# A change to a kernel

A Trainium2 kernel in raw Bass. Each change is traced through the code before it is run; then its result is given, and at the end why.

## The inputs

From the reference program:

~~~python
D_MODEL = 1024
BATCH = 1
SEQ = 512
DEPTH = 1
GRID_W = 64
CTX_LEN = 256
RET_HEADS = 8
RET_QK_DIM = 64
RET_V_DIM = 128
RET_QK_WIDTH = RET_HEADS * RET_QK_DIM
RET_V_WIDTH = RET_HEADS * RET_V_DIM
CHUNK = 128
ROPE_BASE = 10000.0
FOURIER_GROUPS = 4
FOURIER_GROUP_DIM = 128
FOURIER_WIDTH = FOURIER_GROUPS * FOURIER_GROUP_DIM
Q_OFF = 0
K_OFF = Q_OFF + RET_QK_WIDTH
V_OFF = K_OFF + RET_QK_WIDTH
G_OFF = V_OFF + RET_V_WIDTH
F_OFF = G_OFF + RET_V_WIDTH
IN_COLS = F_OFF + FOURIER_WIDTH
N_BRANCHES = 2
FFN_DIM = 2816
CONV_W = 3
N_MOD = 6
EPS = 1e-6
A_GROUPS = 8
A_WIDTH = 1024
A_GROUP_DIM = A_WIDTH // A_GROUPS
N_HEADS = 16
N_KV_HEADS = 4
HEAD_DIM = 64
B_WIDTH = N_HEADS * HEAD_DIM
KV_WIDTH = N_KV_HEADS * HEAD_DIM
WINDOW = 128
BLOCK = 128
N_EXPERTS = 16
CAPACITY_FACTOR = 2
D_EXPERT = 2048
OFF_U = 0
OFF_VA = OFF_U + A_WIDTH
OFF_Q = OFF_VA + A_WIDTH
OFF_K = OFF_Q + B_WIDTH
OFF_VB = OFF_K + KV_WIDTH
OFF_GATE = OFF_VB + KV_WIDTH
_drawn_inputs = setup_inputs
def setup_inputs(seed=0):
    out = dict(first_inputs(seed))
    for name, value in second_inputs(seed + 1).items():
        if name != "x":
            out[name + "_2"] = value
    return out
def setup_inputs(seed=0):
    import zlib
    import numpy as np
    out = dict(_drawn_inputs(seed))
    spreads = {}
    factors = {'b_mod': 4.787,
     'norm1_w': 4.223,
     'b_branch_gate': 8.0,
     'norm2_w': 3.28,
     'conv_b': 8.0,
     'ctx_2': 8.0,
     'c_ctx_2': 6.144,
     'b_ada_2': 5.752,
     'norm1_g_2': 8.0,
     'b_merge_gate_2': 8.0,
     'gmlp_ln_g_2': 8.0,
     'gmlp_ln_b_2': 8.0,
     'b_spatial_2': 8.0,
     'attn_sink_2': 8.0,
     'w_proj_b_2': 3.289,
     'norm2_g_2': 8.0}
    for name, (base, spread) in spreads.items():
        noise = np.random.default_rng([zlib.crc32(name.encode()), seed]).standard_normal(out[name].shape)
        drawn = base * np.exp(spread * noise) if base else spread * noise
        out[name] = __import__('jax').numpy.asarray(drawn.astype(out[name].dtype))
    for name, factor in factors.items():
        out[name] = (out[name] * factor).astype(out[name].dtype)
    return out
~~~

## The kernel

This version passes the check below. Parts that the changes do not touch are left out, as marked.

~~~python
from contextlib import ExitStack
import numpy as np
import concourse.bass as bass
from concourse import mybir
F32 = mybir.dt.float32
F32R = mybir.dt.float32r
ALU = mybir.AluOpType
ACT = mybir.ActivationFunctionType
AX = mybir.AxisListType
P = 128
D = 1024
KT = D // P
L = 512
TT = L // P
LC = 256
# ... lines 16 to 30 left out
NE, DE, CAP = 16, 2048, 64
PAIRS = NE // 2
FQ = DE // 512
# ... lines 34 to 37 left out
V3 = dict(w2=0, b=44)
V4 = V1
# ... lines 40 to 46 stand in the diff
MERGE = [(kind, part, nq) for kind in ("gate", "proj") for part in "ab" for nq in range(2)]
def window(i):
    n = i % TT
    b0, b1 = max(n - 1, 0), min(n + 2, TT)
    return i // TT, n, b0, b1, b1 - b0 + CT
# ... lines 52 to 57 left out
class Banks:
    def __init__(self):
        self.tiles, self.where, self.units = [], {}, []
    def add(self, name, by, width=1):
        if width == 2 and len(self.units) % 2:
            self.units.append(None)
        i = len(self.tiles)
        assert name not in self.where, name
        nth = sum(1 for t in self.tiles if t[1] == by) + 1
        self.tiles.append((name, by, len(self.units), nth, width))
        self.where[name] = i
        self.units += [i] * width
    def bank(self, name):
        return self.tiles[self.where[name]][2] % 8
# ... lines 72 to 81 left out
def plan_banks():
# ... lines 83 to 88 left out
    def norm(tag):
        b.add(tag, "A")
        b.add((tag, "wide"), "D")
# ... lines 92 to 127 left out
    for hh in range(2):
# ... lines 129 to 174 left out
    for hh in range(2):
# ... lines 176 to 191 left out
    for t in range(CT):
        b.add(("vc2", t), "A")
# ... lines 194 to 209 stand in the diff
            b.add(("ot", t, hh), "AD"[hh])
    return b
def build_two_blocks(nc, x, c, ctx, c_ctx, w_mod, b_mod, norm1_w, w_in, ret_decay_f, ret_decay_b,
# ... lines 213 to 220 left out
    with es:
        def sb(name, *shape):
            return es.enter_context(nc.sbuf_tensor(name, [P, *shape], F32))
# ... lines 224 to 228 left out
        hT, hT_r = two_types("hT", KT, L)
        arena, arena_r = two_types("arena", AW)
        xT = sb("xT", KT, L)
# ... lines 232 to 234 left out
        mod_cols, mod_cols2 = sb("mod_cols", 48, 2), sb("mod_cols2", 48, 2)
        scale_a = sb("scale_a", 3, KT)
        sc_pad = sb("sc_pad", KT, 32)
        small = sb("small", 160)
        ps = es.enter_context(nc.psum_tensor("ps", [P, 8 * 512], F32))
        def const(name):
            a, b = CONST[name]
            return cst[:, a:b]
        ident = const("ident")
        eps_col = small[:, 0:1]
        def at(off, *dims, rounded=False):
            n = int(np.prod(dims))
            assert off + n <= AW, (off, n)
            v = (arena_r if rounded else arena)[:, off:off + n]
            if len(dims) == 2:
                v = v.rearrange("p (a b) -> p a b", a=dims[0])
            if len(dims) == 3:
                v = v.rearrange("p (a b c) -> p a b c", a=dims[0], b=dims[1])
            if len(dims) == 4:
                v = v.rearrange("p (a b c d) -> p a b c d", a=dims[0], b=dims[1], c=dims[2])
            return v
        def slot(i, k):
# ... lines 257 to 269 stand in the diff
        def tile(name):
            w = banks.tiles[banks.where[name]][4]
            k = banks.bank(name)
            return ps[:, k * 512:k * 512 + 512 * w]
        filled = []
        def claim(pe, name):
            for by, count in banks.before(name):
                pe.wait_ge(FREED[by], count)
            return tile(name)
        def fill(name, last):
            assert banks.where[name] == len(filled), name
            filled.append(name)
            last.then_inc(S["tile_full"], 1)
        def wait_full(eng, name):
            eng.wait_ge(S["tile_full"], banks.where[name] + 1)
            return tile(name)
        evacuated = {"A": 0, "D": 0}
        def free(name, by, last):
            _, b, _, nth, _ = banks.tiles[banks.where[name]]
            evacuated[by] += 1
            assert b == by and nth == evacuated[by], name
            if last is None:
                nc.vector.sem_inc(FREED[by], 1)
            else:
                last.then_inc(FREED[by], 1)
        def wait_freed(eng, name):
            _, by, _, nth, _ = banks.tiles[banks.where[name]]
            eng.wait_ge(FREED[by], nth)
# ... lines 298 to 398 left out
        merged_low = {"m1": at(5120, KT, L, rounded=True), "m2": at(8192, KT, L, rounded=True)}
# ... lines 400 to 402 left out
        root, recip = small[:, 40:44], small[:, 44:48]
# ... lines 404 to 439 left out
        def act_high(k):
# ... lines 441 to 469 left out
                                                               for j in range(2)]
        prob_ts = [at(12800, 4 * PW), spare[:, 0:4 * PW]]
# ... lines 472 to 479 stand in the diff
        aff_t = at(15872, L)
        rank = at(16384, L)
        chosen = at(16896, L)
        aff = at(17408, TT, NE)
# ... lines 484 to 490 stand in the diff
        decay = small[:, 8:24]
        sink = small[:, 24:40]
        ea = small[:, 64:80]
        lg = small[:, 80:96]
        qcol = small[:, 96:108].rearrange("p (a b) -> p a b", a=3)
# ... lines 496 to 503 left out
        def _(sp):
# ... lines 505 to 518 left out
            for k, v in enumerate((ret_decay_f[0], ret_decay_b[0])):
                sp.dma_start(small[:, 8 + 8 * k:16 + 8 * k], v.partition_broadcast(P)).then_inc(S["bcast_in"], 16)
            sp.dma_start(small[:, 24:40], attn_sink_2[0].partition_broadcast(P)).then_inc(S["bcast_in"], 16)
            for n in range(NCH):
# ... lines 523 to 525 left out
                src = chunks[n]
# ... lines 527 to 537 left out
            def load(it, m):
                e, step = 2 * it + m % 2, m // 2 % STEPS
                if m < 4 * STEPS:
                    w = (w_exp_gate_2, w_exp_up_2)[m // (2 * STEPS)]
                    src = w[0, e, 256 * step:256 * step + 256, :].rearrange("(p r) n -> p (r n)", r=2)
                else:
                    src = w_exp_down_2[0, e, 512 * step:512 * step + 512, :].rearrange("(p r) n -> p (r n)", r=4)
# ... lines 545 to 562 left out
        def _(pe):
# ... lines 564 to 601 left out
            def turn(name, parts):
                t = claim(pe, name)
                for o, src in parts:
                    rows = src.shape[0]
                    last = pe.transpose(t[:, o:o + rows], src, ident[0:rows, 0:rows])
                fill(name, last)
            def norm_step(m, tag, width, k):
                t = claim(pe, tag) if k == 0 else tile(tag)
                pe.wait_ge(S["sq_ready"], KT * m + k + 1)
                for j in range(width // P):
                    last = pe.matmul(t[:, j:j + 1], squares(m)[:, k, j * P:(j + 1) * P], mean_ones[:, 0, 0:1],
                                     start=(k + j == 0), stop=(k == KT - 1 and j == width // P - 1))
                if k == KT - 1:
                    fill(tag, last)
            def norm(m, tag, width, between=None, k0=0):
                for k in range(k0, KT):
                    norm_step(m, tag, width, k)
                if between:
                    between()
                pe.wait_ge(S["recip_ready"], m + 1)
                t = claim(pe, (tag, "wide"))
                for j in range(width // P):
                    last = pe.matmul(t[:, j * P:(j + 1) * P], recip[:, j:j + 1].broadcast_to([P, P]), ident,
                                     start=True, stop=True)
                fill((tag, "wide"), last)
# ... lines 627 to 655 left out
            def merge(tag):
                ready = 0 if tag == "m1" else FG + KT
                for i, (kind, part, nq) in enumerate(MERGE):
# ... lines 659 to 662 left out
                    else:
# ... lines 664 to 667 left out
                        if nq == 0:
                            first_tiles(name, tiles, x, "branch_low", ready, kt)
                            ready += kt
                        else:
                            feature_tiles(name, tiles, x, kt=kt)
                    if tag == "m1":
# ... lines 674 to 679 stand in the diff
                first_tiles((tag, 0), [(tag, n) for n in range(4)], x, "merged_low", 0 if mtag == "m1" else KT)
# ... lines 681 to 689 stand in the diff
            turn("vecs", [(i * P, rows_v[0:r, i, :]) for i, r in enumerate((104, 88, 88, 104))])
            w = slot(landed(pe, "x"), TT)
            for k in range(KT):
                turn(("xT", k), [(t * P, w[:, t, k * P:(k + 1) * P]) for t in range(TT)])
# ... lines 694 to 808 left out
            norm(5, "nc2", LC, lambda: feature_tiles(("in2", 1), [("u", 4)], h_parts))
# ... lines 810 to 834 left out
            def att_scores(i, p):
                kv, n, b0, b1, nb = window(i)
# ... lines 837 to 852 left out
                for j in range(2):
                    for o, c in heads:
# ... lines 855 to 859 left out
                        k0, k1 = j * P, LC if whole else (j + 1) * P
# ... lines 861 to 884 left out
            def att_values(i):
                kv, n, b0, b1, nb = window(i)
# ... lines 887 to 900 left out
                pe.wait_ge(S["r_ready"], i + 1)
                for a in range(2):
                    for g in range(2):
# ... lines 904 to 907 left out
                        if a == 1:
                            last.then_inc(S["pv_full"], 1)
# ... lines 910 to 924 left out
                if i >= 2:
                    att_values(i - 2)
# ... lines 927 to 950 stand in the diff
                last = pe.transpose(a[0:NE, t * P:(t + 1) * P], aff[:, t, :], ident)
            fill("affT", last)
            pe.wait_ge(S["rank_ready"], 1)
            a = claim(pe, "slotT")
# ... lines 955 to 964 stand in the diff
                           16 * (loads + it * (PAIR_CHUNKS // SLOTS) + m // SLOTS + 1))
                return slots[m % SLOTS][:, :].rearrange("p (r n) -> p r n", r=rows)
# ... lines 967 to 982 stand in the diff
                    start, stop = j + r == 0, j == STEPS - 1 and r == 1
                    for n in range(FQ):
                        la = pe.matmul(bank(b0 + n)[0:64, :], xe[:, 2 * j + r, 0:64],
                                       wa[:, r, n * 512:(n + 1) * 512], start=start, stop=stop)
                        lb = pe.matmul(bank(b0 + n)[64:128, :], xe[:, 2 * j + r, 64:128],
# ... lines 988 to 992 left out
            def scatter(it, b0):
                pe.wait_ge(S["y_ready"], 2 * it + 2)
# ... lines 995 to 1014 stand in the diff
                        scatter(it - 1, 4)
                if it:
                    pe.wait_ge(S["x_added"], KT * it)
                for j in range(STEPS):
                    widen(it, j, 2 * STEPS, S["up_full"])
# ... lines 1020 to 1023 left out
                for j in range(STEPS):
                    pe.wait_ge(S["hmt_ready"], FQ * it + j + 1)
                    m = 4 * STEPS + 2 * j
                    wa, wb = expert_chunk(it, m, 4), expert_chunk(it, m + 1, 4)
                    for r in range(4):
                        for hh in range(2):
                            la = pe.matmul(bank(4 + hh)[0:64, :], hmid_t[:, 4 * j + r, 0:64],
                                           wa[:, r, hh * 512:(hh + 1) * 512],
                                           start=(j + r == 0), stop=(j == STEPS - 1 and r == 3))
                            lb = pe.matmul(bank(4 + hh)[64:128, :], hmid_t[:, 4 * j + r, 64:128],
                                           wb[:, r, hh * 512:(hh + 1) * 512],
# ... lines 1035 to 1044 stand in the diff
        @block.scalar
        def _(act_e):
            A = act_e.activation
            def copy_out(name, dst, func=ACT.Copy, width=512, **kw_):
                t = wait_full(act_e, name)[:, 0:width]
                free(name, "A", A(dst, t, func, **kw_))
            def norm_squares(m, tag, src, width, written=None, between=None):
                A(small[:, 4:5], eps_col, ACT.Sqrt)
                for k in range(KT):
                    if written:
                        written(k)
                    A(squares(m)[:, k, 0:width], src[:, k, 0:width], ACT.Square).then_inc(S["sq_ready"], 1)
                if m:
                    act_e.wait_ge(S["recip_ready"], m)
# ... lines 1059 to 1062 left out
            def norm_affine(m, dst, width, a, shift, high=None, nth=None):
                for k in range(KT + 1):
                    if k < KT:
                        act_e.wait_ge(S["scaled"], KT * m + k + 1)
                        A(dst[:, k, 0:width], dst[:, k, 0:width], ACT.Identity, bias=shift(k), scale=a(k)).then_inc(
                            S["h4_ready"] if m == 6 else S["h_plain"], 1)
                    if k and high:
                        round_h(nth, k - 1, high, dst)
            def round_h(nth, k, high, src):
                act_e.wait_ge(S["h_plain"], KT * nth + k + 1)
                A(high(k, 0, src.shape[2]), src[:, k, :], ACT.Copy).then_inc(S["h_rounded"], 1)
# ... lines 1074 to 1099 left out
            def merge_gates(tag, vi):
                for i, (kind, part, nq) in enumerate(MERGE):
                    prepare((tag, kind, part, nq))
                    if kind == "gate":
                        first = 8 if (tag == "m1") == (part == "a") else 0
# ... lines 1105 to 1165 left out
            def decayed_queries(j):
# ... lines 1167 to 1170 left out
                A(qdec[:, 1, :], tpos, ACT.Exp, scale=qcol[:, 1, j:j + 1],
                  bias=qcol[:, 2, j:j + 1]).then_inc(S["table_in"], 1)
# ... lines 1173 to 1226 left out
            for j in range(UPN):
                prepare(("up", j))
                for n in range(4):
# ... lines 1230 to 1233 left out
                    A(conv[:, n, :], t, ACT.Identity, bias=cols[:, 2, 44 + f:45 + f],
                      scale=cols[:, 1, 44 + f:45 + f]).then_inc(S["conv_mid"], 1)
# ... lines 1236 to 1290 left out
            def att_exp(i, p):
                kv, n, _, _, nb = window(i)
                act_e.wait_ge(S["nm_ready"], 2 * i + p + 1)
                for g in range(2):
# ... lines 1295 to 1304 left out
                    A(probs2[j % 6][:, 0:nb * P], ps[:, c:c + nb * P], ACT.Exp,
                      bias=neg_m[:, i % 2, r:r + 1], accum_out=den[:, i % 2, r:r + 1]).then_inc(S["exp_done"], 1)
            def att_sink(i):
                act_e.wait_ge(S["sink_arg"], i + 1)
                act_e.wait_ge(S["exp_done"], 4 * i + 4)
                A(sink_e[:, i % 2, :], sink_t[:, i % 2, :], ACT.Exp).then_inc(S["sink_exp"], 1)
            def att_keep(i, u):
                act_e.wait_ge(S["at_full"], sum(window(x)[4] for x in range(i)) + u + 1)
                A(prob_ts[i % 2][:, 512 * u:512 * u + 512], ps[:, (6 + u % 2) * 512:(7 + u % 2) * 512],
                  ACT.Copy).then_inc(S["at_kept_a"], 1)
# ... lines 1315 to 1334 left out
            act_e.wait_ge(S["pv_full"], 2 * UNITS)
            merge_gates("m2", 3)
# ... lines 1337 to 1355 stand in the diff
                for n in range(FQ):
                    if n < FQ - 1:
                        act_e.wait_ge(S["gate_full"], (FQ - 1) * it + n + 1)
                    else:
                        act_e.wait_ge(S["chunk_free"], free_before + 2 * STEPS)
                    A(hmid[:, n * 512:(n + 1) * 512], ps[:, n * 512:(n + 1) * 512], ACT.Silu).then_inc(
                        S["silu_done"], 1)
                for n in range(FQ):
                    act_e.wait_ge(S["hmt_full"], FQ * it + n + 1)
                    A(hmid_t[:, 4 * n:4 * n + 4, :].rearrange("p a b -> p (a b)"),
                      ps[:, n * 512:(n + 1) * 512], ACT.Copy).then_inc(S["hmt_ready"], 1)
# ... lines 1367 to 1369 left out
                for hh in range(2):
                    A(y_sb[:, hh * 512:(hh + 1) * 512], ps[:, (4 + hh) * 512:(5 + hh) * 512],
                      ACT.Copy).then_inc(S["y_ready"], 1)
            norm_squares(7, "nf2", xT, L, lambda k: act_e.wait_ge(S["x_added"], KT * (PAIRS - 1) + k + 1))
            act_e.wait_ge(S["recip_ready"], len(norm_tags))
# ... lines 1375 to 1377 left out
        def _(ve):
            chained = [0]
            def link(ins):
                chained[0] += 1
                ins.then_inc(S["dve_chain"], 1)
                ve.wait_ge(S["dve_chain"], chained[0])
            def wide(v, *shape):
                return v.broadcast_to(list(shape))
# ... lines 1386 to 1412 left out
            def norm_scale(m, tag, src, dst, width, weight=None, between=None, split_h=None):
                n = width // P
                wait_freed(ve, tag)
                if m:
                    wait_full(ve, (norm_tags[m - 1], "wide"))
                ve.reciprocal(recip[:, 0:n], root[:, 0:n]).then_inc(S["recip_ready"], 1)
                if between:
                    between()
                r = wait_full(ve, (tag, "wide"))[:, 0:width]
                for k in range(KT + 2):
                    if split_h and k >= 2:
                        low_h(split_h[0], k - 2, *split_h[1:], dst)
                    if k >= KT:
                        continue
                    if weight is None:
                        last = ve.tensor_tensor(dst[:, k, 0:width], src[:, k, 0:width], r, ALU.mult)
                    else:
                        last = ve.scalar_tensor_tensor(dst[:, k, 0:width], src[:, k, 0:width], weight(k),
                                                       r, ALU.mult, ALU.mult)
                    last.then_inc(S["scaled"], 1)
                ve.wait_ge(S["scaled"], KT * (m + 1))
                free((tag, "wide"), "D", None)
# ... lines 1435 to 1446 left out
                free(name, "D", ve.tensor_tensor(dst.rearrange("p (h e) -> p h e", e=DV), t,
                                                 wide(negmean[:, 4:8].unsqueeze(2), P, 4, DV), ALU.add))
# ... lines 1449 to 1452 left out
            def branch_rest(tag, p):
                done = (0 if tag == "m1" else FG + KT) + (branches[tag][0][1] if p else 0)
                for k in range(branches[tag][p][1]):
                    ve.wait_ge(S["branch_high"], done + k + 1)
                    ve.tensor_tensor(branch_lows[tag][p][:, k, :], branch_views[tag][p][:, k, :],
                                     (h_high, h_low)[p][:, k, :].bitcast(F32), ALU.subtract).then_inc(
# ... lines 1459 to 1472 left out
                        free(name, "D", ve.tensor_tensor(v, t, v, ALU.mult))
# ... lines 1474 to 1483 left out
            def residual(names, gate, cc, n0=0):
                for n, name in enumerate(names, n0):
                    t = wait_full(ve, name)
                    free(name, "D", ve.scalar_tensor_tensor(xT[:, n, :], t, cc[:, gate + n, 0:1], xT[:, n, :],
# ... lines 1488 to 1496 stand in the diff
            wait_full(ve, "vecs")
            for i, r in enumerate((104, 88, 88, 104)):
                last = ve.tensor_copy(cols[:, i, 0:r], tile("vecs")[:, i * P:i * P + r])
            free("vecs", "D", last)
            for k in range(1, KT, 2):
                free(("xT", k), "D", ve.tensor_copy(xT[:, k, :], wait_full(ve, ("xT", k))))
# ... lines 1503 to 1516 left out
            ve.tensor_scalar(lg, ea, -1.0, None, ALU.mult).then_inc(S["decay_ready"], 1)
# ... lines 1518 to 1522 left out
            ve.tensor_scalar(qcol[:, 2, :], qcol[:, 1, :], -float(L + 1), None, ALU.mult).then_inc(
# ... lines 1524 to 1546 left out
            free("S", "D", ve.tensor_copy(state[:, :, :, :].rearrange("p d j e -> p (d j e)"), t))
# ... lines 1548 to 1690 left out
            def att_out(i):
# ... lines 1692 to 1694 left out
                ve.wait_ge(S["pv_full"], 2 * (i + 1))
                link(ve.tensor_copy(v, t[:, 0, :, :]))
                ve.tensor_tensor(v, v, t[:, 1, :, :], ALU.mult).then_inc(S["pv_free"], 1)
# ... lines 1698 to 1706 left out
            for i in range(UNITS + 2):
# ... lines 1708 to 1718 left out
                    att_out(i - 2)
                if 6 <= i < 10:
# ... lines 1721 to 1735 stand in the diff
            ve.tensor_tensor(aff, aff, wide(rt_small[:, 4:8].unsqueeze(2), P, TT, NE), ALU.mult).then_inc(
                S["aff_ready"], 1)
            free("affT", "D", ve.tensor_copy(aff_t[0:NE, :], wait_full(ve, "affT")[0:NE, :]))
            wait_freed(ve, "affT")
            src = aff_t[0:NE, :]
            for i in range(CAP // 8):
                link(ve.max(top8[0:NE, :], src))
                link(ve.match_replace(out=rt_work[0:NE, :], in_to_replace=top8[0:NE, :], in_values=src,
                                      imm_value=-1.0))
# ... lines 1745 to 1768 stand in the diff
                    b = b0 + d % 4
                    ve.scalar_tensor_tensor(xT[:, d, :], ps[:, b * 512:(b + 1) * 512],
# ... lines 1771 to 1776 stand in the diff
                    if n < FQ - 1:
                        ve.wait_ge(S["up_full"], (FQ - 1) * it + n + 1)
                    else:
                        ve.wait_ge(S["chunk_free"], LOOP_FREE + it * PAIR_CHUNKS + 4 * STEPS)
# ... lines 1781 to 1793 stand in the diff
                free(("ot", t, 1), "D", ve.tensor_scalar(out_sb[:, t, 512:1024], wait_full(ve, ("ot", t, 1)),
                                                         recip[:, t:t + 1], None, ALU.mult))
        @block.gpsimd
        def _(po):
            po.memset(mean_ones[:, 0, :], 1.0 / D).then_inc(S["ones_ready"], 1)
            po.memset(mean_ones[:, 1, :], 1.0 / DV).then_inc(S["ones_ready"], 1)
            po.memset(eps_col, EPS).then_inc(S["ones_ready"], 1)
            po.memset(sc_pad[:, :, :], 0.0).then_inc(S["ones_ready"], 1)
            def rope_cosines(tag, i, g, cs, rawbuf, rcosbuf):
# ... lines 1803 to 1805 left out
                po.tensor_tensor(rcosbuf[:, i % 2, :], rawbuf[:, i % 2, :], cs[:, 0, :], ALU.mult).then_inc(
# ... lines 1807 to 1817 left out
            def table_argument(h):
# ... lines 1819 to 1822 left out
                po.tensor_scalar(tb, d, 0.0, ea[:, 8 + h:9 + h], ALU.min, ALU.mult).then_inc(S["pool_chain"], 1)
# ... lines 1824 to 1860 left out
            po.dma_start(sc_pad[:, :, 0:NE], w_router_2[0].rearrange("(k p) e -> p k e", p=P)).then_inc(
# ... lines 1862 to 1868 left out
            for g in range(NG):
                wait_freed(po, ("mix", g))
                wait_freed(po, ("u", g))
                po.tensor_tensor(ug[:, g, :], ug[:, g, :], mixed[:, g % 2, :], ALU.mult).then_inc(
# ... lines 1873 to 1877 left out
            for i in range(8):
                rope_cosines("q2", i, 8 + i, rope_cs2, raw2, rcos2)
# ... lines 1880 to 1893 stand in the diff
    f = np.float32
    c = np.zeros((P, NCONST), f)
    def put(name, v):
        a, b = CONST[name]
        c[:, a:b] = v
# ... lines 1899 to 1908 left out
    put("swap1", swap(32))
    put("swap2", swap(16))
    mask = np.zeros((P, 2, P), f)
# ... lines 1912 to 1924 stand in the diff
    a1 = np.concatenate([row[None] * inv[:, None], col[None] * inv[:, None]], 0)
    a1 = np.tile(a1, (4, 1)).astype(np.float64)
    a2 = np.concatenate([np.tile(row[None] * inv[:, None], (2, 1)), np.tile(col[None] * inv[:, None], (2, 1))], 0)
    a2 = np.tile(a2, (2, 1)).astype(np.float64)
# ... lines 1929 to 1959 left out
~~~

## The check

Each version is built for the chip and then run in the instruction-level simulator with its race detector on. The run must end, and the outputs must be finite and agree with the reference within bounds. A version can fail by a data race, a semaphore race, a deadlock, NaN or inf, wrong values, a read of memory that it has not written, or a refusal by the build. The simulator fills memory that was never written with NaN and refuses most reads of bytes that still belong to an earlier tile.

## Change 1, to the kernel above

~~~diff
--- before.py
+++ after.py
@@ -40,7 +40,7 @@
 CONST = {}
 _n = 0
 for _name, _w in (("ident", 128), ("swap1", 128), ("swap2", 128), ("mask", 256), ("iota", 64),
-                  ("age", 4), ("modsel", 2), ("routesel", NE)):
+                  ("age", 4), ("modsel", 2), ("slotcol", 1)):
     CONST[_name] = (_n, _n + _w)
     _n += _w
 NCONST = _n
@@ -194,16 +194,16 @@
     merge("m2")
     for n in range(KT):
         b.add(("out2", n), "D")
-    norm("n4")
-    b.add("routeT", "A")
+        if n == 3:
+            b.add("rbias", "D")
     b.add("router", "D")
+    b.add("n4", "A")
     for t in range(TT):
         for hh in range(2):
-            b.add(("ht", t, hh), "AD"[hh])
+            b.add(("ht", t, hh), "A")
+    b.add("perm", "A")
     b.add("affT", "D")
     b.add("slotT", "D")
-    for q in range(PAIRS):
-        b.add(("wt", q), "AD"[q % 2])
     b.add("nf2", "A")
     for t in range(TT):
         for hh in range(2):
@@ -257,13 +257,13 @@
             return slots[i % SLOTS][:, :].rearrange("p (k n) -> p k n", k=k)
         names = """landed0 landed1 landed2 landed3 landed4 landed5 chunk_free tile_full freed_a freed_d consts_in
             vecs_in bcast_in dve_chain pool_chain ones_ready silu_ready mods_ready high_ready low_ready
-            loads_turn wsel_half merged_high merged_low branch_high branch_low act_high act_low h_plain
+            loads_turn merged_high merged_low branch_high branch_low act_high act_low h_plain
             h_rounded h4_ready sq_ready recip_ready scaled h_ready rope_cos rope_in q_ready kw_ready
             decay_ready qdec_ready dist_in table_in table_arg table_exp table_ready o_square g_ready
             merged_ready conv_mid gelu_ready act_ready ln_ready ln_stats ln_root ya_ready exp_done
             kdup_ready mask_ready as_half as_full nm_ready sink_arg sink_exp at_full at_kept_a at_kept_d
-            r_ready pv_full pv_free row_ready aff_exp router_in aff_ready rank_ready sel_ready wsel_ready
-            xe_full xe_ready gate_full up_full silu_done hm_ready hmt_full hmt_ready y_ready sc_full x_added
+            r_ready pv_full pv_free row_ready aff_exp router_in router_w aff_ready rank_ready sel_ready wsel_full
+            wsel_ready xe_full xe_low xe_high gate_full up_full silu_done hm_ready hmt_full hmt_ready y_ready sc_full x_added
             stored decay_exp stage2_in""".split()
         S = {n: es.enter_context(nc.semaphore(n)) for n in names}
         FREED = {"A": S["freed_a"], "D": S["freed_d"]}
@@ -472,8 +472,8 @@
         mask_r = spare_r[:, 6 * PW:6 * PW + 2 * P].rearrange("p (m s) -> p m s", m=2)
         ident_r = at(17920, P, rounded=True)
         h2_tok = at(0, TT, D)
-        sel = at(4096, TT, D)
-        wsel_t = at(8192, PAIRS, L)
+        sels = [at(4096 + 512 * i, TT, P) for i in range(2)]
+        wsel_ts = [at(5120 + 512 * i, L) for i in range(2)]
         xe = at(12288, KT, P)
         y_sb = at(13312, D)
         rt_work = at(15360, L)
@@ -484,7 +484,9 @@
         rt_small = at(17472, 64)
         slot_of = at(17536, TT, NE)
         top8 = at(17600, 8)
-        wsel = hT[:, :, :].rearrange("p a b -> p (a b)").rearrange("p (t n) -> p t n", t=TT)
+        route_bias = rt_small[:, 16:32]
+        perm_cols = rt_small[:, 32:48].rearrange("p (v r j) -> p v r j", v=2, r=2)
+        slot_w = rt_small[:, 48:50]
         hmid = hT[:, 0:4, :].rearrange("p a b -> p (a b)")
         hmid_t = hT[:, 4:8, :].rearrange("p a b -> p (a b)").rearrange("p (k n) -> p k n", k=16)
         out_sb = at(0, TT, D)
@@ -674,6 +676,23 @@
                         mod_step("mod1", 4 + i, 4)
                 if tag == "m1":
                     mod_turn("mod1", 11)
+            def route_bias_tile():
+                pe.wait_ge(S["router_in"], 16)
+                t = claim(pe, "rbias")
+                for k in range(KT):
+                    last = pe.matmul(t[:, 0:NE], mod_cols2[:, 24 + k, 0:1].broadcast_to([P, P]), sc_pad[:, k, 0:NE],
+                                     start=(k == 0), stop=(k == KT - 1))
+                fill("rbias", last)
+            def route_step(k):
+                if k == 0:
+                    pe.wait_ge(S["router_w"], 1)
+                r = claim(pe, "router") if k == 0 else tile("router")
+                wait_freed(pe, ("out2", k))
+                for t in range(TT):
+                    last = pe.matmul(r[:, t * NE:(t + 1) * NE], xT[:, k, t * P:(t + 1) * P], sc_pad[:, k, NE:2 * NE],
+                                     start=(k + t == 0), stop=(k == KT - 1 and t == TT - 1))
+                if k == KT - 1:
+                    fill("router", last)
             def out_proj(tag, mtag, m, norm_tag):
                 low = merged_low[mtag]
                 x = (h_parts[0], lambda k, a, b: low[:, k, a:b])
@@ -681,9 +700,13 @@
                 if tag == "out1":
                     pe.wait_ge(S["silu_ready"], 4)
                     mod_step("mod2", 0, 0)
+                else:
+                    route_bias_tile()
                 for n in range(4, KT):
                     feature_tiles((tag, 1), [(tag, n)], x, c0=n % 4 * P)
                     for k in {4: (0, 1, 2), 5: (3,), 6: (4,), 7: (5,)}[n]:
+                        if tag == "out2":
+                            route_step(k)
                         norm_step(m, norm_tag, L, k)
             pe.wait_ge(S["consts_in"], 16)
             pe.wait_ge(S["vecs_in"], 16 * 18)
@@ -927,24 +950,19 @@
             pe.wait_ge(S["pv_free"], UNITS)
             merge("m2")
             out_proj("out2", "m2", 6, "n4")
-            norm(6, "n4", L, k0=6)
-            pe.wait_ge(S["router_in"], 16)
-            r = claim(pe, "routeT")
-            for k in range(KT):
-                g = 32 * (k % 4)
-                pe.wait_ge(S["h4_ready"], k + 1)
-                last = pe.matmul(r[g:g + 32, :], sc_pad[:, k, :], hT[:, k, :], start=(k < 4), stop=(k >= 4),
-                                 tile_position=(0, g))
-            fill("routeT", last)
-            r = claim(pe, "router")
-            wait_freed(pe, "routeT")
-            for t in range(TT):
-                last = pe.matmul(r[:, t * NE:(t + 1) * NE], rt_work[:, t * P:(t + 1) * P], const("routesel"),
-                                 start=True, stop=True)
-            fill("router", last)
+            for k in range(6, KT):
+                route_step(k)
+                norm_step(6, "n4", L, k)
             for t in range(TT):
                 for hh in range(2):
-                    turn(("ht", t, hh), [(k * P, hT[:, 4 * hh + k, t * P:(t + 1) * P]) for k in range(4)])
+                    turn(("ht", t, hh), [(k * P, xT[:, 4 * hh + k, t * P:(t + 1) * P]) for k in range(4)])
+            pe.wait_ge(S["mods_ready"], 3)
+            v = claim(pe, "perm")[:, 0:16].rearrange("p (v r j) -> p v r j", v=2, r=2)
+            for r in range(2):
+                for g in range(2):
+                    for i, src in enumerate((scale_a[:, 2, g:KT:2], mod_cols2[:, 24 + g:24 + KT:2, 0])):
+                        last = pe.matmul(v[64 * g:64 * g + 64, i, r, :], ident[:, r:P:2], src, start=True, stop=True)
+            fill("perm", last)
             pe.wait_ge(S["aff_ready"], 1)
             a = claim(pe, "affT")
             for t in range(TT):
@@ -955,10 +973,6 @@
             for t in range(TT):
                 last = pe.transpose(a[:, t * NE:(t + 1) * NE], rank[0:NE, t * P:(t + 1) * P], ident[0:NE, 0:NE])
             fill("slotT", last)
-            pe.wait_ge(S["wsel_ready"], TT - 2)
-            pe.wait_ge(S["wsel_half"], 2)
-            for q in range(PAIRS):
-                turn(("wt", q), [(t * P, wsel[:, t, q * P:(q + 1) * P]) for t in range(TT)])
             def expert_chunk(it, m, rows):
                 loads = sum(len(chunks[n]) for n in range(m % SLOTS, NCH, RAW)) if m % SLOTS < RAW else 0
                 pe.wait_ge(S[f"landed{m % SLOTS}"],
@@ -967,16 +981,21 @@
             def bank(b, n=1):
                 return ps[:, b * 512:(b + n) * 512]
             def gather(it):
+                pe.wait_ge(S["sel_ready"], it + 1)
                 for j in range(STEPS):
                     for r in range(2):
                         d = 2 * j + r
                         for t in range(TT):
                             last = pe.matmul(bank(6, 2)[:, d * P:(d + 1) * P],
                                              h2_tok[:, t, 256 * j + r:256 * j + 256:2],
-                                             sel[:, t, it * P:(it + 1) * P], start=(t == 0), stop=(t == TT - 1))
+                                             sels[it % 2][:, t, :], start=(t == 0), stop=(t == TT - 1))
                         if d % 4 == 3:
                             last.then_inc(S["xe_full"], 1)
             def widen(it, j, first, full):
+                if first == 0 and j == 0:
+                    pe.wait_ge(S["xe_low"], it + 1)
+                if first == 0 and j == 2:
+                    pe.wait_ge(S["xe_high"], it + 1)
                 wa, wb = expert_chunk(it, first + 2 * j, 2), expert_chunk(it, first + 2 * j + 1, 2)
                 b0 = 0 if first == 0 else 4
                 for r in range(2):
@@ -995,20 +1014,28 @@
                 for d in range(KT):
                     if d >= 4:
                         pe.wait_ge(S["x_added"], KT * it + d - 3)
-                    pe.matmul(bank(b0 + d % 4), y_sb[:, d * P:(d + 1) * P], wsel_t[:, it, :],
+                    pe.matmul(bank(b0 + d % 4), y_sb[:, d * P:(d + 1) * P], wsel_ts[it % 2],
                               start=True, stop=True).then_inc(S["sc_full"], 1)
+            def weigh(it):
+                pe.wait_ge(S["hmt_ready"], FQ * it + 2)
+                pe.matmul(bank(0), ident[0:NE, 2 * it:2 * it + 2].unsqueeze(2).broadcast_to([NE, 2, 64]),
+                          rank[0:NE, :], start=True, stop=True)
+                for t in range(TT):
+                    last = pe.matmul(bank(1)[:, 0:2], sels[it % 2][:, t, :], aff[:, t, 2 * it:2 * it + 2],
+                                     start=(t == 0), stop=(t == TT - 1))
+                last.then_inc(S["wsel_full"], 1)
             def turn_hidden(it, n):
                 pe.wait_ge(S["hm_ready"], FQ * it + n + 1)
                 for r in range(4):
                     last = pe.transpose(bank(n)[:, r * P:(r + 1) * P],
                                         hmid[:, n * 512 + r:(n + 1) * 512:4], ident)
                 last.then_inc(S["hmt_full"], 1)
-            wait_freed(pe, ("wt", PAIRS - 1))
-            wait_freed(pe, ("wt", PAIRS - 2))
-            pe.wait_ge(S["sel_ready"], TT)
+            wait_freed(pe, "perm")
+            wait_freed(pe, "slotT")
             gather(0)
             for it in range(PAIRS):
-                pe.wait_ge(S["xe_ready"], 2 * it + 2)
+                if it:
+                    pe.wait_ge(S["wsel_ready"], it)
                 for j in range(STEPS):
                     widen(it, j, 0, S["gate_full"])
                     if j == 0 and it:
@@ -1035,10 +1062,13 @@
                                            start=(j + r == 0), stop=(j == STEPS - 1 and r == 3))
                     la.then_inc(S["chunk_free"], 1)
                     lb.then_inc(S["chunk_free"], 1)
+                    if j == 1:
+                        weigh(it)
+            pe.wait_ge(S["wsel_ready"], PAIRS)
             scatter(PAIRS - 1, 0)
             for k in range(KT):
                 norm_step(7, "nf2", L, k)
-            pe.wait_ge(S["scaled"], 8 * KT)
+            pe.wait_ge(S["scaled"], 7 * KT)
             for t in range(TT):
                 for hh in range(2):
                     turn(("ot", t, hh), [(k * P, hT[:, 4 * hh + k, t * P:(t + 1) * P]) for k in range(4)])
@@ -1337,19 +1367,26 @@
             for nq in range(2):
                 prepare(("out2", nq))
             norm_squares(6, "n4", xT, L, lambda k: wait_freed(act_e, ("out2", k)))
-            norm_affine(6, hT, L, lambda k: scale_a[:, 2, k:k + 1], lambda k: mod_cols2[:, 24 + k, 0:1])
-            copy_out("routeT", rt_work)
+            A(small[:, 5:6], eps_col, ACT.Exp)
+            act_e.wait_ge(S["recip_ready"], 7)
+            def keep_tokens(t, hh):
+                copy_out(("ht", t, hh), h2_tok[:, t, 512 * hh:512 * hh + 512], scale=recip[:, t:t + 1])
+            keep_tokens(0, 0)
             act_e.wait_ge(S["row_ready"], 1)
             A(aff[:, :, :], aff[:, :, :], ACT.Exp).then_inc(S["aff_exp"], 1)
             for t in range(TT):
-                copy_out(("ht", t, 0), h2_tok[:, t, 0:512])
-            for q in range(0, PAIRS, 2):
-                copy_out(("wt", q), wsel_t[:, q, :])
+                for hh in range(2):
+                    if t + hh:
+                        keep_tokens(t, hh)
+            copy_out("perm", perm_cols.rearrange("p v r j -> p (v r j)"), width=16)
+            wait_freed(act_e, "perm")
             def keep_gathered(it):
-                for hh in range(2):
-                    act_e.wait_ge(S["xe_full"], 2 * it + hh + 1)
-                    A(xe[:, 4 * hh:4 * hh + 4, :].rearrange("p a b -> p (a b)"),
-                      ps[:, (6 + hh) * 512:(7 + hh) * 512], ACT.Copy).then_inc(S["xe_ready"], 1)
+                act_e.wait_ge(S["xe_full"], 2 * it + 1)
+                for d in range(4):
+                    j, r = divmod(d, 2)
+                    last = A(xe[:, d, :], ps[:, 6 * 512 + d * P:6 * 512 + (d + 1) * P], ACT.Identity,
+                             bias=perm_cols[:, 1, r, j:j + 1], scale=perm_cols[:, 0, r, j:j + 1])
+                last.then_inc(S["xe_low"], 1)
             keep_gathered(0)
             for it in range(PAIRS):
                 free_before = LOOP_FREE + it * PAIR_CHUNKS
@@ -1488,9 +1525,16 @@
                                                             ALU.mult, ALU.add))
             def projected(tag, cc):
                 prepare((tag, 0))
+                if tag == "out2":
+                    ve.wait_ge(S["router_in"], 16)
+                    ve.tensor_tensor(sc_pad[:, :, NE:2 * NE], sc_pad[:, :, 0:NE],
+                                     wide(scale_a[:, 2, :].unsqueeze(2), P, KT, NE), ALU.mult).then_inc(
+                                         S["router_w"], 1)
                 residual([(tag, n) for n in range(4)], 16, cc)
                 if tag == "out1":
                     prepare(("mod2", 0))
+                else:
+                    free("rbias", "D", ve.tensor_copy(route_bias, wait_full(ve, "rbias")[:, 0:NE]))
                 residual([(tag, 4)], 16, cc, 4)
                 prepare((tag, 1))
                 residual([(tag, n) for n in range(5, KT)], 16, cc, 5)
@@ -1721,15 +1765,18 @@
                     gate_low(i - 6)
             merged_tiles("m2")
             projected("out2", mod_cols2)
-            norm_scale(6, "n4", xT, hT, L)
+            wait_freed(ve, "n4")
+            wait_full(ve, ("nc2", "wide"))
+            ve.reciprocal(recip[:, 0:TT], root[:, 0:TT]).then_inc(S["recip_ready"], 1)
+            ve.wait_ge(S["recip_ready"], 7)
             r = wait_full(ve, "router")[:, 0:TT * NE].rearrange("p (t e) -> p t e", e=NE)
             top = rt_small[:, 0:TT]
-            link(ve.tensor_reduce(top, r, AX.X, ALU.max))
-            free("router", "D", ve.tensor_tensor(aff, r, wide(top.unsqueeze(2), P, TT, NE), ALU.subtract))
+            free("router", "D", ve.tensor_tensor(aff, r, wide(recip[:, 0:TT].unsqueeze(2), P, TT, NE), ALU.mult))
             wait_freed(ve, "router")
-            ve.sem_inc(S["row_ready"], 1)
-            for t in range(TT):
-                free(("ht", t, 1), "D", ve.tensor_copy(h2_tok[:, t, 512:1024], wait_full(ve, ("ht", t, 1))))
+            link(ve.tensor_tensor(aff, aff, wide(route_bias.unsqueeze(1), P, TT, NE), ALU.add))
+            link(ve.tensor_reduce(top, aff, AX.X, ALU.max))
+            ve.tensor_tensor(aff, aff, wide(top.unsqueeze(2), P, TT, NE), ALU.subtract).then_inc(
+                S["row_ready"], 1)
             ve.wait_ge(S["aff_exp"], 1)
             link(ve.tensor_reduce(rt_small[:, 4:8], aff, AX.X, ALU.add))
             link(ve.reciprocal(rt_small[:, 4:8], rt_small[:, 4:8]))
@@ -1745,24 +1792,40 @@
                 src = rt_work[0:NE, :]
             link(ve.tensor_tensor(chosen[0:NE, :], rt_work[0:NE, :], aff_t[0:NE, :], ALU.not_equal))
             link(ve.tensor_tensor_scan(rank[0:NE, :], chosen[0:NE, :], chosen[0:NE, :], 0.0, ALU.add, ALU.bypass))
-            link(ve.tensor_tensor(rank[0:NE, :], rank[0:NE, :], chosen[0:NE, :], ALU.mult))
-            ve.tensor_scalar(rank[0:NE, :], rank[0:NE, :], -1.0, None, ALU.add).then_inc(S["rank_ready"], 1)
+            ve.tensor_tensor(rank[0:NE, :], rank[0:NE, :], chosen[0:NE, :], ALU.mult).then_inc(S["rank_ready"], 1)
             free("slotT", "D", ve.tensor_copy(slot_of[:, :, :].rearrange("p a b -> p (a b)"),
                                               wait_full(ve, "slotT")[:, 0:TT * NE]))
             wait_freed(ve, "slotT")
-            for t in range(TT):
-                s3 = sel[:, t, :].rearrange("p (e j) -> p e j", e=NE)
-                ve.tensor_tensor(s3, wide(const("iota").unsqueeze(1), P, NE, CAP),
-                                 wide(slot_of[:, t, :].unsqueeze(2), P, NE, CAP), ALU.is_equal).then_inc(
-                                     S["sel_ready"], 1)
-            ve.wait_ge(S["sel_ready"], TT)
-            for t in range(2, TT):
-                ve.tensor_tensor(wsel[:, t, :].rearrange("p (e j) -> p e j", e=NE),
-                                 sel[:, t, :].rearrange("p (e j) -> p e j", e=NE),
-                                 wide(aff[:, t, :].unsqueeze(2), P, NE, CAP), ALU.mult).then_inc(
-                                     S["wsel_ready"], 1)
-            for q in range(1, PAIRS, 2):
-                free(("wt", q), "D", ve.tensor_copy(wsel_t[:, q, :], wait_full(ve, ("wt", q))))
+            def select(it):
+                if it >= 2:
+                    ve.wait_ge(S["wsel_full"], it - 1)
+                for e in range(2):
+                    last = ve.tensor_tensor(sels[it % 2][:, :, 64 * e:64 * e + 64],
+                                            wide(const("iota").unsqueeze(1), P, TT, CAP),
+                                            wide(slot_of[:, :, 2 * it + e].unsqueeze(2), P, TT, CAP), ALU.is_equal)
+                last.then_inc(S["sel_ready"], 1)
+            def keep_gathered(it):
+                ve.wait_ge(S["xe_full"], 2 * it + 2)
+                if it == 0:
+                    wait_freed(ve, "perm")
+                for d in range(4, 8):
+                    j, r = divmod(d, 2)
+                    last = ve.tensor_scalar(xe[:, d, :], ps[:, 6 * 512 + d * P:6 * 512 + (d + 1) * P],
+                                            perm_cols[:, 0, r, j:j + 1], perm_cols[:, 1, r, j:j + 1],
+                                            ALU.mult, ALU.add)
+                last.then_inc(S["xe_high"], 1)
+            def weighed(it):
+                ve.wait_ge(S["wsel_full"], it + 1)
+                if it >= 2:
+                    ve.wait_ge(S["sc_full"], KT * (it - 1))
+                ve.tensor_copy(slot_w[0:64, 0:1], bank(1)[0:64, 0:1])
+                link(ve.tensor_copy(slot_w[64:128, 0:1], bank(1)[64:128, 1:2]))
+                ve.tensor_scalar(wsel_ts[it % 2], bank(0), const("slotcol"), slot_w[:, 0:1],
+                                 ALU.is_equal, ALU.mult).then_inc(S["wsel_ready"], 1)
+            def bank(b):
+                return ps[:, b * 512:(b + 1) * 512]
+            select(0)
+            keep_gathered(0)
             def add_scattered(it, b0):
                 for d in range(KT):
                     ve.wait_ge(S["sc_full"], KT * it + d + 1)
@@ -1771,6 +1834,8 @@
                                             mod_cols2[:, 40 + d, 0:1], xT[:, d, :],
                                             ALU.mult, ALU.add).then_inc(S["x_added"], 1)
             for it in range(PAIRS):
+                if it + 1 < PAIRS:
+                    select(it + 1)
                 if it:
                     add_scattered(it - 1, 4)
                 for n in range(FQ):
@@ -1781,13 +1846,16 @@
                     ve.wait_ge(S["silu_done"], FQ * it + n + 1)
                     ve.tensor_tensor(hmid[:, n * 512:(n + 1) * 512], hmid[:, n * 512:(n + 1) * 512],
                                      ps[:, (4 + n) * 512:(5 + n) * 512], ALU.mult).then_inc(S["hm_ready"], 1)
+                if it + 1 < PAIRS:
+                    keep_gathered(it + 1)
+                weighed(it)
             add_scattered(PAIRS - 1, 0)
             for k in range(KT):
                 w = cols[:, 3, V1["final"] + k:V1["final"] + k + 1]
                 ve.wait_ge(S["x_added"], KT * (PAIRS - 1) + k + 1)
                 ve.tensor_scalar(hT[:, k, :], xT[:, k, :], w, None, ALU.mult).then_inc(S["scaled"], 1)
             wait_freed(ve, "nf2")
-            wait_full(ve, ("n4", "wide"))
+            wait_freed(ve, ("ht", TT - 1, 1))
             ve.reciprocal(recip[:, 0:TT], root[:, 0:TT]).then_inc(S["recip_ready"], 1)
             ve.wait_ge(S["recip_ready"], len(norm_tags))
             for t in range(TT):
@@ -1880,14 +1948,6 @@
             for i in range(2):
                 rope_cosines("k2", i, 16 + i, rope_cs2, raw2, rcos2)
             add_parts("m2")
-            wait_full(po, ("ht", TT - 1, 1))
-            po.wait_ge(S["aff_ready"], 1)
-            for t in range(2):
-                po.wait_ge(S["sel_ready"], t + 1)
-                po.tensor_tensor(wsel[:, t, :].rearrange("p (e j) -> p e j", e=NE),
-                                 sel[:, t, :].rearrange("p (e j) -> p e j", e=NE),
-                                 aff[:, t, :].unsqueeze(2).broadcast_to([P, NE, CAP]), ALU.mult).then_inc(
-                                     S["wsel_half"], 1)
 def rope_table(angles, sign_rows):
     return np.stack([np.cos(angles), np.sin(angles)], 1)
 def shape_constants():
@@ -1912,13 +1972,13 @@
     mask[:, 0] = np.where(n >= p, 0.0, -1e30)
     mask[:, 1] = np.where(n <= p, 0.0, -1e30)
     put("mask", mask.reshape(P, 2 * P))
-    put("iota", np.arange(CAP)[None, :])
+    put("iota", np.arange(CAP)[None, :] + 1)
+    put("slotcol", np.arange(P)[:, None] % CAP + 1)
     put("age", np.concatenate([LC - 1 - p, LC - 1 - P - p, p, P + p], 1))
     sel = np.zeros((P, 2), f)
     for g in range(4):
         sel[32 * g, 0] = sel[32 * g + 1, 1] = 1.0
     put("modsel", sel)
-    put("routesel", np.tile(np.eye(32, NE, dtype=f), (4, 1)))
     t = np.arange(L)
     row, col = (t // 64).astype(f), (t % 64).astype(f)
     inv = (f(10000.0) ** (-np.arange(16, dtype=f) / f(16))).astype(f)
~~~

### Trace

1. Inventory, in the diff's order.
 - CONST: `routesel` (NE wide) becomes `slotcol` (1 wide).
 - Banks: n4 loses its wide tile, routeT and the wt tiles go, rbias and perm come, and every ht is freed by "A".
 - Semaphores: out go wsel_half and xe_ready. In come router_w, wsel_full, xe_low, xe_high.
 - Arena: `sels` 4096..5120, `wsel_ts` 5120..6144, and rt_small columns 16:32, 32:48, 48:50.
 - PE: route_bias_tile, route_step, raw xT transposes, perm, a sel_ready wait in gather, split xe waits, weigh, final scaled at 7*KT.
 - ACT: ht copies scaled by recip, perm copy, affine on the low half of xe.
 - DVE: scaled router weights, bias copy, logits, select, keep_gathered, weighed.
 - Pool: its wsel half is removed. Host constants: iota + 1, slotcol.

2. Bank plan against fill order. Let out2 0 be unit s. Then out2 0..3 are s..s+3, rbias s+4, out2 4..7 s+5..s+8, router s+9, n4 s+10, ht s+11..s+18, perm s+19, affT s+20, slotT s+21, nf2 s+22. PE fills rbias before the `for n in range(4, KT)` loop. Router and n4 are claimed at n=4 but filled only at k=7, router first, so `banks.where[name] == len(filled)` holds. Router takes out2 1's bank and n4 takes out2 2's; both claims wait for counts that DVE reaches without PE. Frees by D run out2 0..3, rbias, out2 4..7, router, affT, slotT. Frees by A run n4, eight ht, perm, nf2. Both match `nth`.

3. Does nf2 move onto a bank still read by the last scatter? The old nf2 stood at s+8+4+8+2+8 = s+30; the new one is at s+22. These agree modulo 8, so nf2 and the ot tiles keep their physical banks.

4. Algebra of the router. route_step sums xT times scale times W, in four 16-column groups of one bank, with `start=(k + t == 0)`. The first matmul clears the bits of the bank; the groups t=1..3 find clear bits at k=0 and overwrite, then accumulate, as the Trainium skill's PSUM page describes. DVE multiplies by recip per token and adds route_bias, the sum of shift times W. That equals the old affine logits. Multiplication by recip indexes [P, TT] over tokens, which is right.

5. Who writes the router operands? sc_pad columns 16:32 are written by DVE after `router_in`, and `router_w` orders PE. rbias reads columns 0:16 after `router_in` 16. xT[:, k] is ordered by `wait_freed(pe, ("out2", k))`. The add of route_bias follows `wait_freed(ve, "router")`, a D count later than rbias. Other tenants of arena 17488..17504 during out2 are in left-out lines, so that cannot be settled here.

6. Deadlock in out2? DVE waits for rbias after residual 0..3; PE fills it after out2 0..3 and before out2 4. PE at n=6 needs out2 4 freed and at n=7 out2 5. Those frees need tiles already filled. No cycle is visible in the printed lines.

7. recip and scaled. norm_scale now runs for m=0..5, giving scaled 48; the final eight bring 56 = 7*KT. recip_ready reaches 6, then 7 at n4, then 8. The n4 reciprocal waits for `("nc2", "wide")`, the last PE reader. The last reciprocal waits for `("ht", TT - 1, 1)`, the last ACT reader. Closed by those waits.

8. perm. For partition p and d=2j+r the gathered feature is 256j+2p+r. Row m of group g gets row 2m+r of column 2j+g through `ident[:, r:P:2]` and `g:KT:2`. For p=70, j=1, r=1 the feature is 397: column 3, row 13; g=1, m=6 gives 2*6+1=13 and 2+1=3. Correct. Outputs start at partition 0 or 64 with 64 columns. Several starts in one bank clear bits only and nothing accumulates afterwards. The increments behind `mods_ready` 3 are left out; PE data order is anyway covered by router_w for scale_a, and the tiles carrying mod_cols2 were freed long before.

9. Gather. `wait_freed` on perm and slotT covers all A and D tiles, so banks 6 and 7 are free. sels holds slot_of == 1..64; unchosen tokens carry 0 and match nothing, so dropping the -1 agrees with iota + 1. Scale and shift after gathering are exact algebra, since each of the 64 slots holds exactly one token. ACT reads bank 6 after xe_full 2it+1; PE is then in bank 7. DVE reads bank 7 after 2it+2.

10. Suspicion: scatter(it-1, 4) writes bank 7 at d=3 after widen j=0, which waits for xe_low only; can DVE still be reading bank 7? DVE's order is keep_gathered(it), then weighed(it-1), whose increment brings wsel_ready to it. PE starts trip it with `pe.wait_ge(S["wsel_ready"], it)`. The Trainium skill gives VectorE strict FIFO, so the bank 7 read is over. That wait also closes DVE's reads of banks 0 and 1 before the gate matmuls. At it=0 there is no scatter, and up comes after the xe_high wait.

11. weigh. At down j=1, hmt_ready 4it+2 says ACT has emptied banks 0 and 1. Bank 0 receives rank of expert 2it on partitions 0..63 and of 2it+1 on 64..127; K is 16. Bank 1 columns 0:2 receive slot weights; DVE takes column 0 for the lower half and column 1 for the upper. `is_equal, mult` with slotcol 1..64 gives the transposed weighted selection. Each DVE instruction has one PSUM tensor and SBUF scalars. The lhsT is a three-dimensional broadcast [16, 2, 64] of 128 columns; its steps along the partition are encodable, though acceptance by the builder is not printed.

12. Reuse over two slots. select(1) in trip 0 needs no wait. select(2) in trip 1 waits for wsel_full 1, which is weigh(0), later on PE than gather(0). select(7) waits for 6, weigh(5). weighed(2) waits for sc_full 8, all of scatter(0), issued in trip 1; weighed(7) waits for 48, scatter(5). slot_w is rewritten only after wsel_full it+1, and PE passed wsel_ready it before it. The last scatter waits for wsel_ready 8 before touching banks 0..3.

13. Cycle in the loop? The place of the gather(it+1) call is left out. Placed in trip it after the hidden turns, it needs sel_ready it+2, given by select(it+1) at DVE's trip start; its xe_full releases keep_gathered(it+1), then weighed(it). weigh(it) needs only hmt_ready. With that placement there is no cycle, and xe is rewritten only after the up matmuls are complete.

14. ACT. `keep_tokens(0, 0)` needs ht 0, whose bank was out2 3's. ht 6 needs router freed and ht 7 needs n4 freed; neither depends on a later ACT step. Then row_ready comes from DVE alone. Copy with a per-partition scale is ordinary ACTIVATE input. perm_cols is read by ACT and DVE after their waits on perm. aff passes DVE, ACT, DVE by row_ready and aff_exp. The removed Pool block had no remaining waiter.

15. Weighing. No fault follows from the printed lines. Residual risks are the arena tenancy of route_bias, the mods_ready count and the three-dimensional lhsT. The riskiest new access is the scatter's write of bank 7 against DVE's gathered read, closed by `pe.wait_ge(S["wsel_ready"], it)`. The forecast is a pass.

Verdict before the run: it passes the check (chance of passing: 82 in 100).

### Result

The version was refused by the build.

~~~text
AssertionError: matmul: the stationary operand (lhsT) lowers to [[711, 16], [1, 2], [0, 64]], which must be a [K, M] pattern with exactly one free dimension (got 3 dims including the partition dim); slice or rearrange lhsT so its free dims merge (the compiler back end: "RHS AP can only have one free dimension")
  line 2017, in kernel: build_two_blocks(nc, *args, out)
  line 564, in build_two_blocks: @block.tensor
  line 1066, in _: weigh(it)
  line 1021, in weigh: pe.matmul(bank(0), ident[0:NE, 2 * it:2 * it + 2].unsqueeze(2).broadcast_to([NE, 2, 64]),
~~~

## Trying a fix

The message refuses the stationary operand of the first matmul in `weigh`: `[[711, 16], [1, 2], [0, 64]]` is 16 partitions of the 711-column constant tensor, two adjacent `ident` columns, and each repeated 64 times at step 0. Steps 1 and 0 cannot merge, and the operand may have one free dimension only. Step 11 left the builder's acceptance open. The change set this off with `.unsqueeze(2).broadcast_to([NE, 2, 64])`. A repair must still put rank of expert `2 * it` on partitions 0..63 and of `2 * it + 1` on 64..127. Two matmuls do that, each broadcasting one column to `[NE, 64]`, without new storage. Other lhsT operands added by the change, in `route_bias_tile`, `route_step`, perm, `gather` and the `sels` matmul, each have one free dimension.

~~~diff
--- before.py
+++ after.py
@@ -1019,6 +1019,8 @@
             def weigh(it):
                 pe.wait_ge(S["hmt_ready"], FQ * it + 2)
-                pe.matmul(bank(0), ident[0:NE, 2 * it:2 * it + 2].unsqueeze(2).broadcast_to([NE, 2, 64]),
-                          rank[0:NE, :], start=True, stop=True)
+                for e in range(2):
+                    pe.matmul(bank(0)[64 * e:64 * e + 64, :],
+                              ident[0:NE, 2 * it + e:2 * it + e + 1].broadcast_to([NE, 64]),
+                              rank[0:NE, :], start=True, stop=True)
                 for t in range(TT):
                     last = pe.matmul(bank(1)[:, 0:2], sels[it % 2][:, t, :], aff[:, t, 2 * it:2 * it + 2],
~~~

Each lhsT becomes 16 partitions by one step-0 dimension of 64. The two outputs cover separate quadrants of bank 0, so neither `start=True` clears the other's bits, and both precede the matmul that raises `wsel_full`; no count changes. The new risk is K of 16 with an output at partition 64; perm used that start with K of 128 and was not refused. The run may still expose arena tenancy or left-out waits, since the first build never reached simulation. A pass is likelier. Chance of passing: 76 in 100.

The patched version passed the check.

The run confirms that two one-column broadcasts satisfy the build and the simulator; the patched version was not run on a chip. The patch cures the fault and adds no wait or count. It gives up the single matmul for both experts' ranks; no other part of the change goes. One detail of the cause is false: it lists `gather` among the "lhsT operands added by the change", but its `h2_tok` operand is unchanged.

## Why change 1 failed

Without a DoubleRow `perf_mode`, as here, a stationary operand must lower to a [K, M] pattern with exactly one free dimension; the rule comes from the build's message. Two free dimensions with counts above 1 merge only when the outer step equals the inner step times the inner count, which a broadcast inside a slice of two columns does not meet. Before the change the transposed weighted selection came from elementwise products and `turn`, and the broadcast operand in `norm` repeated one single column.

On a chip. The build refuses this version, so no program exists and nothing reaches a chip.

The trace in hindsight. Step 11 went wrong. It reached the deciding operand, named "a three-dimensional broadcast [16, 2, 64] of 128 columns", and closed with "its steps along the partition are encodable, though acceptance by the builder is not printed". What an access pattern can encode was taken as enough for a stationary operand. The printed line was enough to find steps 1 and 0 that cannot merge. The neighbours also pointed there: `ident[:, r:P:2]`, `sels[it % 2][:, t, :]` and `recip[:, j:j + 1].broadcast_to([P, P])` all have one free dimension, and this operand has two. Step 15 listed it as a residual risk but gave the rank of riskiest access to bank 7, and its forecast of a pass was wrong.

Step 1 omitted several edits of the change, among them ACT's `A(small[:, 5:6], eps_col, ACT.Exp)`, PE's waits on `wsel_ready` and DVE's dropped -1 on `rank`, though later steps used the last two. Step 10's claim about bank 7 is supported by DVE's order and the `wsel_ready` wait, and the patched version passed with both unchanged.

To carry over. When a change adds a matmul or gives one a new stationary operand, write out that operand's [step, count] pairs, above all after `unsqueeze` and `broadcast_to`, and test whether the free dimensions merge into one; a step of 0 inside a nonzero step does not, where both counts are above 1.
